# A change to a kernel

A Trainium2 kernel in raw Bass. Each change is traced through the code before it is run; then its result is given, and at the end why.

## The inputs

From the reference program:

~~~python
D_MODEL = 1024
BATCH = 1
SEQ = 256
DEPTH = 1
HEAD_DIM = 64
N_HEADS_MOBA = 8
N_HEADS_SB = 8
D_MOBA = N_HEADS_MOBA * HEAD_DIM
D_SB = N_HEADS_SB * HEAD_DIM
MOBA_BLOCK = 256
MOBA_TOP_K = 3
Q_CHUNK = 128
ROPE_THETA = 500000.0
ROPE_DIM = HEAD_DIM // 4
D_FF = 2816
FFN_RES = 0.5
EPS = 1e-6
D_IN = 3 * D_MOBA + 3 * D_SB + 2 * D_MODEL
NEG = -1e30
N_HEADS_FOX = 8
N_HEADS_DSA = 8
N_IDX_HEADS = 8
IDX_DIM = 64
TOPK_MAX = 256
Q_BLOCK = 128
N_BUCKETS = 32
MAX_DISTANCE = 128
NEG_INF = -1e30
FOX_W = N_HEADS_FOX * HEAD_DIM
DSA_W = N_HEADS_DSA * HEAD_DIM
IDX_Q_W = N_IDX_HEADS * IDX_DIM
IN_SPLITS = (FOX_W, FOX_W, FOX_W, N_HEADS_FOX,
             DSA_W, HEAD_DIM, HEAD_DIM,
             IDX_Q_W, IDX_DIM, N_IDX_HEADS,
             D_MODEL, D_MODEL)
IN_WIDTH = 3 * FOX_W + N_HEADS_FOX + DSA_W + 2 * HEAD_DIM + IDX_Q_W + IDX_DIM + N_IDX_HEADS + 2 * D_MODEL
_drawn_inputs = setup_inputs
def setup_inputs(seed=0):
    out = dict(first_inputs(seed))
    for name, value in second_inputs(seed + 1).items():
        if name != "x":
            out[name + "_2"] = value
    return out
def setup_inputs(seed=0):
    import zlib
    import numpy as np
    out = dict(_drawn_inputs(seed))
    spreads = {}
    factors = {'b_gate': 8.0,
     'ffn1_norm_2': 4.404,
     'mix_norm_2': 3.404,
     'b_forget_2': 41.151,
     'fox_q_norm_2': 8.0,
     'fox_k_norm_2': 8.0,
     'dsa_q_norm_2': 8.0,
     'dsa_k_norm_2': 8.0,
     'ffn2_norm_2': 7.235,
     'rel_bias_2': 3.108}
    for name, (base, spread) in spreads.items():
        noise = np.random.default_rng([zlib.crc32(name.encode()), seed]).standard_normal(out[name].shape)
        drawn = base * np.exp(spread * noise) if base else spread * noise
        out[name] = __import__('jax').numpy.asarray(drawn.astype(out[name].dtype))
    for name, factor in factors.items():
        out[name] = (out[name] * factor).astype(out[name].dtype)
    return out
~~~

## The kernel

This version passes the check below. Parts that the changes do not touch are left out, as marked.

~~~python
from contextlib import ExitStack
import concourse.bass as bass
from concourse import mybir
F32 = mybir.dt.float32
F32R = mybir.dt.float32r
I32 = mybir.dt.int32
ALU = mybir.AluOpType
ACT = mybir.ActivationFunctionType
AX_X = mybir.AxisListType.X
P = 128
SEQ = 256
DM = 1024
FF = 2816
HD = 64
NH = 8
HW = NH * HD
KC = DM // P
TT = SEQ // P
NB = 512
CH = 256
NCH = FF // CH
EPS = 1e-6
NEG = -1e30
TOPK = min(256, SEQ // 4)
SC = 384
SLOTS = 4
# ... lines 27 to 31 left out
BASE = {}
# ... lines 33 to 35 left out
    BASE[_ph] = _n
# ... lines 37 to 40 left out
PREP_OF = {"F0": 0, "M0": 1, "F1": 2, "F2": 3, "M1": 4, "F3": 5}
NARROW = BASE["M1"] + 2
NW = 208
# ... lines 44 to 50 left out
PHASES = ("F0", "M0", "F1", "F2", "M1", "F3")
STEPS = [(ph, i, us) for ph in PHASES for i, us in enumerate(steps_of(ph))]
def next_units(phase, i):
    n = next(k for k, s in enumerate(STEPS) if s[:2] == (phase, i)) + 1
    return STEPS[n][2] if n < len(STEPS) else []
# ... lines 56 to 82 left out
        for slot, kind, what in items_of(b):
# ... lines 84 to 112 left out
LAST_SLOT = 48
INV_FREQ = [500000.0 ** (-k * 2.0 / 16) for k in range(8)]
C_ID, C_CAUSAL, C_PAST, C_GE, C_ONE, C_LE, C_END = 0, 128, 512, 896, 1024, 1152, 1280
def build(nc, a, out):
    ctx = ExitStack()
    with ctx:
        def sb(name, shape, dt=F32):
            return ctx.enter_context(nc.sbuf_tensor(name, shape, dt))
        def sem(name):
            return ctx.enter_context(nc.semaphore(name))
        bank = [ctx.enter_context(nc.psum_tensor(f"bank{i}", [P, NB], F32)) for i in range(8)]
# ... lines 124 to 127 left out
        xg = sb("xg", [P, TT, DM])
        xT_hi = sb("xT_hi", [P, KC, SEQ], F32R)
        xT_lo = sb("xT_lo", [P, KC, SEQ], F32R)
        gain = [sb(f"gain{i}", [P, DM]) for i in range(2)]
        gate = sb("gate", [P, TT, 2 * DM])
        const = sb("const", [P, C_END])
# ... lines 134 to 139 left out
        def mb(name, shape, dt=F32):
            return mix.enter_context(nc.sbuf_tensor(name, shape, dt))
# ... lines 142 to 151 left out
        with late:
            kT_b = late.enter_context(nc.sbuf_tensor("kT_b", [P, HW // P, SEQ], F32))
# ... lines 154 to 158 left out
        index, work = gate[:, 1, DM:DM + SC], gate[:, 0, DM:DM + SC]
# ... lines 160 to 167 left out
        ss = cols(14)
        rstd = cols(14)
        nv, ny, nt = cols(16), cols(16), cols(16)
# ... lines 171 to 176 left out
        lgt = cols(16)
        m8 = cols(16)
        ngt = cols(2)
        freq = cols(8)
        cosr = cols(16)
        sinr = cols(16)
        posf = cols(2)
        bfor = cols(8)
        posi = sb("posi", [P, 2], I32)
        nyi = sb("nyi", [P, 16], I32)
# ... lines 187 to 199 stand in the diff
        x_turned = sem("x_turned")
        xT_hi_done = sem("xT_hi_done")
        xT_lo_done = sem("xT_lo_done")
        squared = sem("squared")
        rstd_done = sem("rstd_done")
# ... lines 205 to 234 left out
        mT_lo = sem("mT_lo")
        logf = sem("logf")
        lnf = sem("lnf")
        vrow_mm = sem("vrow_mm")
        vrow_sb = sem("vrow_sb")
        vrow_out = sem("vrow_out")
        table_in = sem("table_in")
        b_row_in = [sem("b_row_in0"), sem("b_row_in1")]
        pos_in = sem("pos_in")
        freq_set = sem("freq_set")
        ang_done = sem("ang_done")
        sin_done = sem("sin_done")
# ... lines 247 to 250 left out
        ident = const[:, C_ID:C_ID + P]
# ... lines 252 to 256 left out
        bias_rows = nc.dram_tensor("bias_rows", [NH, P, SC], F32).ap()
# ... lines 258 to 264 left out
        gains = ["ffn1_norm", "mix_norm", "ffn2_norm", "final_norm",
                 "ffn1_norm_2", "mix_norm_2", "ffn2_norm_2"]
# ... lines 267 to 275 stand in the diff
            return bank[2 + 2 * tt + n] if ph[0] == "F" else bank[2 * n + tt]
        def wait_quarter(eng, ph, q):
            if ph[0] == "F":
                if q < 3:
                    eng.wait_ge(tile_done, TILES[ph] + NCH + q + 1)
                else:
                    eng.wait_ge(unit_used, BASE[ph] + FFN_UNITS)
            elif q % 2 == 0:
                eng.wait_ge(tile_done, TILES[ph] + PROJ + 4 + q // 2 + 1)
            else:
                eng.wait_ge(unit_used, BASE[ph] + MIX_UNITS - 2 + 2 * (q // 2))
        def wait_chunk(eng, ph, j, tt):
            if tt == 0:
                eng.wait_ge(tile_done, TILES[ph] + j + 1)
            else:
                eng.wait_ge(unit_used, BASE[ph] + 2 * j + 2)
        def head_bank(it):
            return bank[6 + it.m % 2]
# ... lines 294 to 301 stand in the diff
            def put(u, dst, src):
                sp.dma_start(dst, src).then_inc(raw_in[u % SLOTS], 16)
            def load_gate_up(f, c, hf, u, i=0, k=0):
                free(u, i, k)
                slot = raw[u % SLOTS][:].rearrange("p (k n) -> p k n", k=4)
# ... lines 307 to 309 left out
            def load_rows(w, u, r0, rows, c0, width):
                free(u)
                slot = raw[u % SLOTS][:, 0:rows * width].rearrange("p (k n) -> p k n", k=rows)
# ... lines 313 to 316 left out
            def load_narrow(u, hf):
                free(u)
                slot = raw[u % SLOTS][:, 0:4 * NW].rearrange("p (k n) -> p k n", k=4)
# ... lines 320 to 323 left out
            for ph in PHASES:
                u0 = BASE[ph]
                if ph[0] == "F":
# ... lines 327 to 332 stand in the diff
                        load_gate_up(f, 1, 1, u0 + 3)
                        load_gate_up(f, 2, 0, u0 + 4)
                        load_gate_up(f, 2, 1, u0 + 5)
                        first = 3
                    else:
                        first = 1
# ... lines 339 to 359 left out
            for q, (tt, n) in enumerate(Q_FFN):
                sp.wait_ge(gained, 4 * 7 + q + 1)
                sp.dma_start(out[0, tt * P:(tt + 1) * P, n * NB:(n + 1) * NB],
                             x[:, tt, n * NB:(n + 1) * NB]).then_inc(stored, 16)
# ... lines 364 to 391 stand in the diff
                            pool.wait_ge(evac_dve, 2 * (g - 1))
                        pool.dma_start(b_row[g % 2][:], a["b_gate"][g * NB:(g + 1) * NB].partition_broadcast(P))\
                            .then_inc(b_row_in[g % 2], 16)
# ... lines 395 to 400 stand in the diff
                            pool.dma_start(hg[r * HD:(r + 1) * HD, k:k + 1],
                                           a[name].rearrange("(d o) -> d o", o=1)).then_inc(mix_in, 16)
                    pool.dma_start(bfor, a["b_forget_2"].partition_broadcast(P)).then_inc(mix_in, 16)
        MIX_IN = 16 * 10
        @block.scalar
        def _(act):
            chain = [0]
            def link(ins):
                chain[0] += 1
                ins.then_inc(act_chain, 1)
                act.wait_ge(act_chain, chain[0])
            def split_hi(u, i=0, k=0):
                n = 4 * NW if u in (NARROW, NARROW + 1) else UNIT
                act.wait_ge(raw_in[u % SLOTS], landed(u) + 16 * DMAS * (k // SLOTS) * i)
# ... lines 415 to 433 stand in the diff
                        act.wait_ge(tile_done, TILES[ph] + c + 2 * i + 1)
                    else:
                        act.wait_ge(unit_used, BASE[ph] + 2 * c + 2 + 4 * i)
                    g = GAIN_OF[ph]
                    act.activation(gsil[tt], bank[2 * (c % 2) + tt][:, 0:CH], ACT.Silu,
                                   scale=rstd[:, 2 * g + tt:2 * g + tt + 1]).then_inc(silu_done, 1)
            def hidden_hi(ph, c, i=0):
                act.wait_ge(h_turned, NCH * FFN_OF[ph] + c + 2 * i + 1)
                act.activation(hT_hi[:, bass.ds(2 * c + 4 * i, 2), :],
# ... lines 443 to 451 stand in the diff
                        silu(ph, j, i)
                        split_hi(u0 + 4 + 2 * j, i, 4)
                        hidden_hi(ph, j, i)
                        split_hi(u0 + 5 + 2 * j, i, 4)
                for s in range(NCH, NCH + 6):
# ... lines 457 to 459 left out
                    for u in us[:1]:
                        split_hi(u)
                    if s == NCH:
# ... lines 463 to 472 stand in the diff
                    def mv(dst, src, last=False):
                        ins = act.activation(dst, src, ACT.Copy, scale=r(tt))
                        if last:
                            ins.then_inc(evac_act, 1)
                    if j == 0:
                        act.wait_ge(rstd_done, g + 1)
                    for tt in range(TT):
                        src = bank[2 * (j % 2) + tt]
# ... lines 481 to 561 left out
                for slot in range(LAST_SLOT):
# ... lines 563 to 591 left out
                    if slot == 42:
                        act.wait_ge(gated if b == 1 else evac_dve, 8)
# ... lines 594 to 622 stand in the diff
        @block.vector
        def _(dve):
            chain = [0]
            def link(ins):
                chain[0] += 1
                ins.then_inc(dve_chain, 1)
                dve.wait_ge(dve_chain, chain[0])
            def split_lo(u, i=0, k=0):
                n = 4 * NW if u in (NARROW, NARROW + 1) else UNIT
                dve.wait_ge(hi_done, u + k * i + 1)
# ... lines 633 to 676 stand in the diff
                    dve.wait_ge(silu_done, 2 * NCH * FFN_OF[ph] + 2 * c + tt + 1 + 4 * i)
                    dve.scalar_tensor_tensor(hs[c % 2][tt], bank[2 * (c % 2) + tt][:, CH:2 * CH],
                                             rstd[:, 2 * g + tt:2 * g + tt + 1], gsil[tt],
                                             ALU.mult, ALU.mult).then_inc(h_done, 1)
            def hidden_lo(ph, c, i=0):
                dve.wait_ge(hT_hi_done, NCH * FFN_OF[ph] + c + 2 * i + 1)
                k = bass.ds(2 * c + 4 * i, 2)
                dve.tensor_tensor(hT_lo[:, k, :], bank[6 + c % 2][:].rearrange("p (k t) -> p k t", k=2),
# ... lines 685 to 693 stand in the diff
                        split_lo(u0 + 4 + 2 * j, i, 4)
                        hidden_lo(ph, j, i)
                        split_lo(u0 + 5 + 2 * j, i, 4)
                for s in range(NCH, NCH + 6):
# ... lines 698 to 700 left out
                    for u in us[:1]:
                        split_lo(u)
                    if s == NCH:
# ... lines 704 to 709 stand in the diff
                v = hss[:, 0:TT * n].rearrange("p (t h) -> p t h", t=TT)
                link(dve.tensor_reduce(v, tmp.rearrange("p t (h d) -> p t h d", d=HD), AX_X, ALU.add))
                link(rsqrt(hss[:, 0:TT * n], hss[:, 0:TT * n], TT * n, 1.0 / HD))
                for tt in range(TT):
                    ins = dve.tensor_tensor(dst[:, tt, :].rearrange("p (h d) -> p h d", d=HD),
                                            src[:, tt, :].rearrange("p (h d) -> p h d", d=HD),
                                            hss[:, tt * n:(tt + 1) * n].rearrange("p (h o) -> p h o", o=1)
                                            .to_broadcast([P, n, HD]), ALU.mult)
                return ins
# ... lines 719 to 725 stand in the diff
                    v = xg[:].rearrange("p t (h d) -> p t h d", d=HD)
                    tmp = y[1][:].rearrange("p t (k h d) -> p t k h d", k=4, d=8)
                    for tt in range(TT):
# ... lines 729 to 737 left out
                        dve.tensor_tensor(x2, t[2], t[3], ALU.add).then_inc(rows_ready, 1)
# ... lines 739 to 831 left out
                def top_round(k):
                    for tt, c in ((0, slice(0, P)), (1, slice(P, SC))):
                        src = index if k == 0 else work
# ... lines 835 to 853 left out
                def y_turned(it):
                    br, tt = it.what
                    dve.wait_ge(y_hi, 4 * b + 2 * br + tt + 1)
                    t = slice(tt * P, (tt + 1) * P)
# ... lines 858 to 865 stand in the diff
                            dve.wait_ge(unit_used, BASE[ph] + 20 + 2 * br + n + 1)
                        if q == 0:
                            dve.wait_ge(sigmoid, 2 * b + br + 1)
                        c = slice(n * NB, (n + 1) * NB)
                        gt = gate[:, tt, br * DM + n * NB:br * DM + (n + 1) * NB]
                        dst = xg[:, tt, c] if br == 0 else gt
                        ins = dve.tensor_tensor(dst, gt, bank[2 * n + tt][:], ALU.mult)
                        if br == 1:
                            link(ins)
                            ins = dve.tensor_tensor(xg[:, tt, c], xg[:, tt, c], gt, ALU.add)
                        ins.then_inc(merged, 1)
                rounds = {21 + k: k for k in range(TOPK // 8)}
                for slot in range(LAST_SLOT):
# ... lines 879 to 914 left out
                    if q in (0, 2):
                        for u in next_units(ph, j)[q // 2:q // 2 + 1]:
# ... lines 917 to 974 stand in the diff
                wait_quarter(dve, "F3", q)
                dve.scalar_tensor_tensor(x[:, tt, c], acc_bank("F3", tt, n)[:], 0.5, x[:, tt, c],
                                         ALU.mult, ALU.add).then_inc(gained, 1)
        @block.tensor
        def _(pe):
# ... lines 980 to 986 left out
            def four(u, tt, dst, k0, first, last, n=NB):
                for k4 in range(4):
                    mh, ml = rows(u, n, k4, 0, n)
# ... lines 990 to 1013 stand in the diff
                    for k in range(2):
                        ins = pe.transpose(bank[6 + c % 2][:, k * SEQ + tt * P:k * SEQ + (tt + 1) * P],
# ... lines 1016 to 1024 stand in the diff
                        turn_hidden(ph, j, i)
                        chunk(ph, 1 + j, 1, i)
                for d in range(NCH):
                    u = BASE[ph] + 2 * NCH + d
# ... lines 1029 to 1034 stand in the diff
                                      hT_hi, hT_lo, mh, ml, d == 0 and k == 0, d == NCH - 1 and k == 1)
                        if d == NCH - 1 and q < 3:
                            m.then_inc(tile_done, 1)
# ... lines 1038 to 1047 stand in the diff
                        pe.wait_ge(read_sem(was), was.read)
                    return bank[4 + it.i % 2]
# ... lines 1050 to 1124 left out
                def head(it):
# ... lines 1126 to 1135 left out
                    pe.matmul(O[:, HD:P], w[:, SEQ:SC], v[:, 1, :], start=False, stop=True).then_inc(head_out, 1)
                def y_turn(it):
                    br, tt = it.what
                    last = max(t.m for t in HEADS if t.b == b and (t.what[0] in ("moba", "fox")) == (br == 0))
                    pe.wait_ge(head_read, last + 1)
                    S = score_bank(it)
# ... lines 1142 to 1149 stand in the diff
                    if j == 0:
                        pe.wait_ge(xT_lo_done, 4 * PREP_OF[ph] + quarters(ph).index((tt, hf)) + 1)
                    if j >= 2 and hf == 0 and tt == 0:
                        if j - 2 < 6:
                            pe.wait_ge(evac_act, 12 * b + 2 * (j - 1))
                        elif b == 0:
                            pe.wait_ge(evac_dve, 2 * (j - 7))
                        else:
                            pe.wait_ge(gated, 2 * (j - 7))
                    m = four(u, tt, bank[2 * (j % 2) + tt][:, 0:n], 4 * hf, hf == 0, hf == 1, n)
                    if tt == 1:
                        m.then_inc(unit_used, 1)
                    elif hf == 1:
                        m.then_inc(tile_done, 1)
                def branch(br, q):
                    n, tt = divmod(q, 2)
                    u = u0 + 20 + 2 * br + n
                    pe.wait_ge(lo_done, u + 1)
                    ty = [t for t in ITEMS[b] if t.kind == "TY" and t.what == (br, tt)][0]
                    pe.wait_ge(read_d, ty.read)
                    if br == 0:
                        pe.wait_ge(gated if b else evac_dve, 8)
                    else:
# ... lines 1173 to 1182 stand in the diff
                        d = slot - it.slot
                        if (it.kind == "SM" and d == SM_AT["out"]) or (it.kind == "SB" and d == SB_AT["out"]):
# ... lines 1185 to 1190 left out
                            turn(it)
                        if it.kind in ("SM", "SB", "IX") and d == 0:
# ... lines 1193 to 1223 stand in the diff
                else:
                    mixer(int(ph[1]))
# ... lines 1226 to 1232 left out
def constants():
# ... lines 1234 to 1243 left out
    onehot = (np.arange(32)[:, None] == bucket[None, :]).astype(np.float32)
# ... lines 1245 to 1251 left out
    consts, onehot = constants()
# ... lines 1253 to 1263 left out
~~~

## The check

Each version is built for the chip and then run in the instruction-level simulator with its race detector on. The run must end, and the outputs must be finite and agree with the reference within bounds. A version can fail by a data race, a semaphore race, a deadlock, NaN or inf, wrong values, a read of memory that it has not written, or a refusal by the build. The simulator fills memory that was never written with NaN and refuses most reads of bytes that still belong to an earlier tile. The race detector takes semaphore waits and drains, with what follows from them, as order. Queue order serves between TensorE's matmuls and transposes, except in the row-tile case below; on another engine it does not order a compute instruction's write after an earlier compute instruction's read, whatever the distance. It also counts as data races, when nothing orders them, two engines on one PSUM bank and 32-partition quadrant, reads included; two matmuls from different row tiles of one tiling mode into one bank and quadrant; and two Pool instructions in which different Q7 cores both read or both write the same 16 partitions, the cores being counted from each operand's start partition. A wait on an engine's compute instruction covers its earlier compute instructions. Most reads of SBUF or PSUM bytes last written under another tensor's name are refused, padding included.

## Change 1, to the kernel above

~~~diff
--- before.py
+++ after.py
@@ -187,13 +187,16 @@
         ki = sb("ki", [P, 16], I32)
         hs = [[gate[:, 1, DM + (2 * i + t) * CH:DM + (2 * i + t + 1) * CH] for t in range(TT)] for i in range(2)]
         gsil = [gate[:, 0, DM + t * CH:DM + (t + 1) * CH] for t in range(TT)]
-        onehot = gate[:, 1, 0:SC]
+        onehot = gate[0:32, 1, 0:SC]
+        gain_zf = gate[:, 1, 0:DM]
+        lag_rows = gate[0:NH, 1, SC:2 * SC]
         raw_in = [sem(f"raw_in{i}") for i in range(SLOTS)]
         hi_done = sem("hi_done")
         lo_done = sem("lo_done")
         unit_used = sem("unit_used")
         tile_done = sem("tile_done")
-        x_in = sem("x_in")
+        x_in = [sem("x_in0"), sem("x_in1")]
+        ident_in = sem("ident_in")
         const_in = sem("const_in")
         gain_in = sem("gain_in")
         gained = sem("gained")
@@ -267,9 +270,11 @@
         GAIN_OF = {"F0": 0, "M0": 1, "F1": 2, "Z": 3, "F2": 4, "M1": 5, "F3": 6}
         Q_FFN = [(0, 0), (0, 1), (1, 0), (1, 1)]
         Q_MIX = [(0, 0), (1, 0), (0, 1), (1, 1)]
-        PREV = {"M0": "F0", "F1": "M0", "F2": "F1", "M1": "F2", "F3": "M1"}
+        PREV = dict(zip(PHASES[1:], PHASES))
+        NEXT = dict(zip(PHASES, PHASES[1:]))
+        EARLY = {"M0": 1, "F1": 2, "F2": 1, "M1": 1, "F3": 2}
         def quarters(ph):
-            return Q_MIX if ph in ("F1", "F3") else Q_FFN
+            return Q_MIX if ph in ("F0", "F1", "F3") else Q_FFN
         def turn_banks(ph):
             return [4, 5, 6, 7] if ph in ("F0", "F1", "F3") else [0, 1, 6, 7]
         def acc_bank(ph, tt, n):
@@ -294,8 +299,10 @@
         block = ctx.enter_context(nc.Block())
         @block.sync
         def _(sp):
-            sp.dma_start(x[:, 0, :], a["x"][0, 0:P, :]).then_inc(x_in, 16)
-            sp.dma_start(x[:, 1, :], a["x"][0, P:SEQ, :]).then_inc(x_in, 16)
+            def load_x(n):
+                c = slice(n * NB, (n + 1) * NB)
+                for tt in range(TT):
+                    sp.dma_start(x[:, tt, c], a["x"][0, tt * P:(tt + 1) * P, c]).then_inc(x_in[n], 16)
             def free(u, i=0, k=0):
                 if u >= SLOTS:
                     sp.wait_ge(lo_done, u + k * i - SLOTS + 1)
@@ -327,6 +334,8 @@
                     f = FFN_OF[ph]
                     for c in range(1):
                         for hf in range(2):
+                            if ph == "F0":
+                                load_x(hf)
                             load_gate_up(f, c, hf, u0 + 2 * c + hf)
                     if ph == "F0":
                         load_gate_up(f, 1, 0, u0 + 2)
@@ -364,28 +373,24 @@
             sp.wait_ge(stored, 16 * 4)
         @block.gpsimd
         def _(pool):
-            pool.dma_start(gain[0][:], a[gains[0]].partition_broadcast(P)).then_inc(gain_in, 16)
-            pool.dma_start(const[:], a["consts"]).then_inc(const_in, 16)
-            pool.dma_start(onehot[0:32, :], a["onehot"]).then_inc(table_in, 16)
-            pool.dma_start(lgt[0:32, 0:NH], a["rel_bias_2"]).then_inc(table_in, 16)
+            pool.dma_start(const[:, P:], a["consts"][:, P:]).then_inc(const_in, 16)
             for t in range(TT):
                 pool.dma_start(posi[:, t:t + 1], a["positions"][0, t * P:(t + 1) * P]
                                .rearrange("(p o) -> p o", o=1)).then_inc(pos_in, 16)
             for k in range(8):
                 m = nc.gpsimd.memset(freq[:, k:k + 1], INV_FREQ[k])
             m.then_inc(freq_set, 1)
-            for g in range(2):
-                pool.wait_ge(vrow_sb, 4 * g + 4)
-                src = gate[:, 0, 0:4 * SC] if g == 0 else gate[:, 1, SC:5 * SC]
-                pool.dma_start(bias_rows[4 * g:4 * g + 4].rearrange("h p c -> p h c"),
-                               src.rearrange("p (h c) -> p h c", h=4)).then_inc(vrow_out, 16)
-            pool.wait_ge(vrow_out, 32)
+            pool.dma_start(onehot, a["onehot"]).then_inc(table_in, 16)
+            pool.dma_start(lgt[0:32, 0:NH], a["rel_bias_2"]).then_inc(table_in, 16)
             for m in range(1, 7):
-                pool.wait_ge(gain_in, 16 * m)
                 if m >= 2:
-                    pool.wait_ge(gained, 4 * (m - 1))
+                    pool.wait_ge(gain_in, 16 * (m - 1))
+                    pool.wait_ge(gained, 4 * (5 if m == 5 else m - 1))
                 pool.dma_start(gain[m % 2][:], a[gains[m]].partition_broadcast(P)).then_inc(gain_in, 16)
                 if m == 1:
+                    pool.wait_ge(vrow_sb, 1)
+                    pool.dma_start(bias_rows, lag_rows.rearrange("h (o c) -> h o c", o=1).to_broadcast([NH, P, SC]))\
+                        .then_inc(vrow_out, 16)
                     pool.wait_ge(unit_used, BASE["F0"] + FFN_UNITS)
                     for g in range(4):
                         if g >= 2:
@@ -395,6 +400,7 @@
                 if m == 5:
                     pool.wait_ge(unit_used, BASE["F2"] + FFN_UNITS)
                     skew = bass.AP(bias_rows.tensor, P - 1, [[SC - 1, P], [P * SC, NH], [1, SEQ]])
+                    pool.wait_ge(vrow_out, 16)
                     pool.dma_start(toep[:], skew).then_inc(mix_in, 16)
                     for k, name in enumerate(("fox_q_norm_2", "fox_k_norm_2", "dsa_q_norm_2", "dsa_k_norm_2")):
                         for r in range(2):
@@ -415,19 +421,29 @@
                 if u >= SLOTS:
                     act.wait_ge(unit_used, u + k * i - SLOTS + 1)
                 act.activation(w_hi[u % SLOTS][:, 0:n], raw[u % SLOTS][:, 0:n], ACT.Copy).then_inc(hi_done, 1)
-            def prep(ph):
-                p = PREP_OF[ph]
-                for q, (tt, n) in enumerate(quarters(ph)):
-                    act.wait_ge(x_turned, 4 * p + q + 1)
+            def turned_hi(ph, qs):
+                for q in qs:
+                    tt, n = quarters(ph)[q]
+                    act.wait_ge(x_turned, 4 * PREP_OF[ph] + q + 1)
                     act.activation(xT_hi[:, 4 * n:4 * n + 4, tt * P:(tt + 1) * P],
                                    bank[turn_banks(ph)[q]][:].rearrange("p (k t) -> p k t", k=4),
                                    ACT.Copy).then_inc(xT_hi_done, 1)
-                square(GAIN_OF[ph])
-            def square(g):
+            def square(g, after):
                 for tt in range(TT):
-                    act.wait_ge(gained, 4 * (g + 1) if g != 3 else 13)
-                    act.activation(gate[:, tt, 0:DM], x[:, tt, :], ACT.Square,
+                    act.wait_ge(gained, after[tt])
+                    if 2 * g + tt > 0:
+                        act.wait_ge(squared, 2 * g + tt)
+                    act.activation(gate[:, 0, 0:DM], x[:, tt, :], ACT.Square,
                                    accum_out=ss[:, 2 * g + tt:2 * g + tt + 1]).then_inc(squared, 1)
+            def squares(ph):
+                g = GAIN_OF[ph]
+                if ph == "F2":
+                    square(3, (14, 16))
+                    square(4, (18, 20))
+                elif quarters(ph) == Q_MIX:
+                    square(g, (4 * g + 3, 4 * g + 4))
+                else:
+                    square(g, (4 * g + 2, 4 * g + 4))
             def silu(ph, c, i=0):
                 for tt in range(TT):
                     if tt == 0:
@@ -443,9 +459,16 @@
                                bank[6 + c % 2][:].rearrange("p (k t) -> p k t", k=2), ACT.Copy).then_inc(hT_hi_done, 1)
             def ffn(ph):
                 u0 = BASE[ph]
-                prep(ph)
-                for u in next_units(ph, 0):
-                    split_hi(u)
+                if ph == "F0":
+                    split_hi(u0)
+                    turned_hi(ph, (0, 1))
+                    split_hi(u0 + 1)
+                    turned_hi(ph, (2, 3))
+                else:
+                    turned_hi(ph, range(4))
+                split_hi(u0 + 2)
+                squares(ph)
+                split_hi(u0 + 3)
                 act.wait_ge(rstd_done, GAIN_OF[ph] + 1)
                 with act.Fori(0, (NCH - 1) // 2) as i:
                     for j in range(2):
@@ -463,10 +486,18 @@
                         hidden_hi(ph, NCH - 1)
                     for u in us[1:]:
                         split_hi(u)
+                    if ph == "F0" and s == NCH + 1:
+                        act.wait_ge(vrow_mm, 1)
+                        act.activation(lag_rows, bank[1][0:NH, 0:SC], ACT.Copy).then_inc(vrow_sb, 1)
+                    if ph == "F0" and s == NCH + 2:
+                        act.wait_ge(ang_done, 1)
+                        act.activation(sinr, sinr, ACT.Sin).then_inc(sin_done, 1)
+                        act.activation(cosr, cosr, ACT.Sin).then_inc(sin_done, 1)
             def mixer(b):
                 ph = ("M0", "M1")[b]
                 g = GAIN_OF[ph]
-                prep(ph)
+                turned_hi(ph, range(4))
+                squares(ph)
                 def r(tt):
                     return rstd[:, 2 * g + tt:2 * g + tt + 1]
                 def evac(j):
@@ -594,29 +625,21 @@
                         for br in range(2):
                             act.activation(gate[:, :, br * DM:(br + 1) * DM], gate[:, :, br * DM:(br + 1) * DM],
                                            ACT.Sigmoid).then_inc(sigmoid, 1)
-                for u in next_units(ph, 12)[:]:
-                    split_hi(u)
+                late_units = next_units(ph, 12)
                 for q, (tt, n) in enumerate(Q_MIX):
                     act.wait_ge(m_turned, 4 * b + q + 1)
                     act.activation(xT_hi[:, 4 * n:4 * n + 4, tt * P:(tt + 1) * P],
                                    bank[4 + q][:].rearrange("p (k t) -> p k t", k=4), ACT.Copy).then_inc(mT_hi, 1)
+                    if tt == 1:
+                        split_hi(late_units[n])
                 for u in next_units(ph, 13):
                     split_hi(u)
-            for g in range(2):
-                for h in range(4):
-                    act.wait_ge(vrow_mm, 4 * g + h + 1)
-                    dst = gate[:, 0, h * SC:(h + 1) * SC] if g == 0 else gate[:, 1, (h + 1) * SC:(h + 2) * SC]
-                    act.activation(dst, bank[h][:, 0:SC], ACT.Copy).then_inc(vrow_sb, 1)
-            act.wait_ge(ang_done, 1)
-            act.activation(sinr, sinr, ACT.Sin).then_inc(sin_done, 1)
-            act.activation(cosr, cosr, ACT.Sin).then_inc(sin_done, 1)
-            for u in STEPS[0][2]:
-                split_hi(u)
-            act.wait_ge(vrow_out, 32)
+            act.dma_start(gain[0][:, 0:NB], a[gains[0]][0:NB].partition_broadcast(P)).then_inc(x_in[0], 16)
+            act.dma_start(ident, a["consts"][:, 0:P]).then_inc(ident_in, 16)
+            act.dma_start(gain[0][:, NB:], a[gains[0]][NB:].partition_broadcast(P)).then_inc(x_in[1], 16)
             ffn("F0")
             mixer(0)
             ffn("F1")
-            square(3)
             ffn("F2")
             mixer(1)
             ffn("F3")
@@ -633,44 +656,78 @@
                 s = u % SLOTS
                 dve.tensor_tensor(w_lo[s][:, 0:n], raw[s][:, 0:n], w_hi[s][:, 0:n], ALU.subtract).then_inc(lo_done, 1)
             def rsqrt(dst, src, n, mean):
-                link(dve.tensor_scalar(nv[:, 0:n], src, mean, EPS, ALU.mult, ALU.add))
-                link(dve.tensor_scalar(nyi[:, 0:n], nv[:, 0:n].bitcast(I32), 1, None, ALU.logical_shift_right))
-                link(dve.tensor_scalar(nyi[:, 0:n], nyi[:, 0:n], -1.0, float(0x5F3759DF), ALU.mult, ALU.add))
-                y0 = nyi[:, 0:n].bitcast(F32)
-                for k in range(4):
-                    y1 = dst if k == 3 else ny[:, 0:n]
-                    link(dve.tensor_tensor(nt[:, 0:n], y0, y0, ALU.mult))
-                    link(dve.tensor_tensor(nt[:, 0:n], nt[:, 0:n], nv[:, 0:n], ALU.mult))
-                    link(dve.tensor_scalar(nt[:, 0:n], nt[:, 0:n], -0.5, 1.5, ALU.mult, ALU.add))
-                    ins = dve.tensor_tensor(y1, y0, nt[:, 0:n], ALU.mult)
-                    if k < 3:
+                v, t, y0 = nv[:, 0:n], nt[:, 0:n], nyi[:, 0:n]
+                link(dve.tensor_scalar(v, src, mean, EPS, ALU.mult, ALU.add))
+                link(dve.tensor_scalar(y0, v.bitcast(I32), 1, None, ALU.logical_shift_right))
+                dve.tensor_scalar(v, v, -0.5, None, ALU.mult)
+                link(dve.tensor_scalar(y0, y0, -1.0, float(0x5F3759DF), ALU.mult, ALU.add))
+                y0 = y0.bitcast(F32)
+                for k in range(3):
+                    y1 = dst if k == 2 else ny[:, 0:n]
+                    link(dve.tensor_tensor(t, y0, y0, ALU.mult))
+                    link(dve.tensor_tensor(t, t, v, ALU.mult))
+                    ins = dve.scalar_tensor_tensor(y1, t, 1.5, y0, ALU.add, ALU.mult)
+                    if k < 2:
                         link(ins)
                     y0 = y1
                 return ins
-            def residual(ph, scale):
+            def residual(ph, q):
                 prev = PREV.get(ph)
+                g = 3 if ph == "F2" else GAIN_OF[ph]
+                tt, n = quarters(ph)[q]
+                c = slice(n * NB, (n + 1) * NB)
+                if prev:
+                    wait_quarter(dve, prev, q)
+                    link(dve.scalar_tensor_tensor(x[:, tt, c], acc_bank(prev, tt, n)[:],
+                                                  1.0 if prev[0] == "M" else 0.5, x[:, tt, c], ALU.mult, ALU.add))
+                w = gain_zf if ph == "F2" else gain[g % 2][:]
+                dve.tensor_tensor(xg[:, tt, c], x[:, tt, c], w[:, c], ALU.mult).then_inc(gained, 1)
+            def turned_lo(ph, q):
+                tt, n = quarters(ph)[q]
+                dve.wait_ge(xT_hi_done, 4 * PREP_OF[ph] + q + 1)
+                t = slice(tt * P, (tt + 1) * P)
+                dve.tensor_tensor(xT_lo[:, 4 * n:4 * n + 4, t],
+                                  bank[turn_banks(ph)[q]][:].rearrange("p (k t) -> p k t", k=4),
+                                  xT_hi[:, 4 * n:4 * n + 4, t], ALU.subtract).then_inc(xT_lo_done, 1)
+            def seam(ph):
                 g = GAIN_OF[ph]
-                dve.wait_ge(gain_in, 16 * (g + 1))
-                for q, (tt, n) in enumerate(quarters(ph)):
-                    c = slice(n * NB, (n + 1) * NB)
-                    if prev and ph != "F2":
-                        wait_quarter(dve, prev, q)
-                        link(dve.scalar_tensor_tensor(x[:, tt, c], acc_bank(prev, tt, n)[:], scale, x[:, tt, c],
-                                                      ALU.mult, ALU.add))
-                    dve.tensor_tensor(xg[:, tt, c], x[:, tt, c], gain[g % 2][:, c], ALU.mult).then_inc(gained, 1)
-            def prep(ph):
-                p, g = PREP_OF[ph], GAIN_OF[ph]
-                for q, (tt, n) in enumerate(quarters(ph)):
-                    dve.wait_ge(xT_hi_done, 4 * p + q + 1)
-                    t = slice(tt * P, (tt + 1) * P)
-                    dve.tensor_tensor(xT_lo[:, 4 * n:4 * n + 4, t],
-                                      bank[turn_banks(ph)[q]][:].rearrange("p (k t) -> p k t", k=4),
-                                      xT_hi[:, 4 * n:4 * n + 4, t], ALU.subtract).then_inc(xT_lo_done, 1)
-                rms(g)
+                if g:
+                    dve.wait_ge(gain_in, 16 * g)
+                if ph == "F2":
+                    link(dve.tensor_tensor(gain_zf, gain[1][:], gain[0][:], ALU.mult))
+                if ph == "F0":
+                    for h in range(2):
+                        dve.wait_ge(x_in[h], 16 * 3)
+                        residual(ph, 2 * h)
+                        residual(ph, 2 * h + 1)
+                        split_lo(h)
+                        turned_lo(ph, 2 * h)
+                        turned_lo(ph, 2 * h + 1)
+                    return
+                order = ("r0", "r1", "r2", "l0", "l1", "r3", "l2", "l3") if quarters(ph) == Q_MIX else \
+                        ("r0", "r1", "l0", "r2", "l1", "r3", "l2", "l3")
+                for what in order:
+                    (residual if what[0] == "r" else turned_lo)(ph, int(what[1]))
             def rms(g):
                 dve.wait_ge(squared, 2 * (g + 1))
                 rsqrt(rstd[:, 2 * g:2 * g + 2], ss[:, 2 * g:2 * g + 2], 2, 1.0 / DM).then_inc(rstd_done, 1)
                 dve.wait_ge(rstd_done, g + 1)
+            def two_norms():
+                r3, r4 = rstd[:, 6:8], rstd[:, 8:10]
+                for tt in range(TT):
+                    dve.wait_ge(squared, 6 + tt + 1)
+                    dve.tensor_tensor(x[:, tt, :], x[:, tt, :], gain[1][:], ALU.mult).then_inc(gained, 2)
+                rms(3)
+                dve.wait_ge(squared, 10)
+                link(dve.tensor_tensor(ss[:, 8:10], ss[:, 8:10], r3, ALU.mult))
+                link(dve.tensor_tensor(ss[:, 8:10], ss[:, 8:10], r3, ALU.mult))
+                link(rsqrt(r4, ss[:, 8:10], 2, 1.0 / DM))
+                dve.tensor_tensor(r4, r4, r3, ALU.mult).then_inc(rstd_done, 1)
+                dve.wait_ge(rstd_done, 5)
+            def scale_x():
+                for tt in range(TT):
+                    ins = dve.tensor_scalar(x[:, tt, :], x[:, tt, :], rstd[:, 6 + tt:7 + tt], None, ALU.mult)
+                link(ins)
             def hidden(ph, c, i=0):
                 g = GAIN_OF[ph]
                 for tt in range(TT):
@@ -685,9 +742,13 @@
                                   hT_hi[:, k, :], ALU.subtract).then_inc(hT_lo_done, 1)
             def ffn(ph):
                 u0 = BASE[ph]
-                prep(ph)
-                for u in next_units(ph, 0):
-                    split_lo(u)
+                seam(ph)
+                split_lo(u0 + 2)
+                if ph == "F2":
+                    two_norms()
+                else:
+                    rms(GAIN_OF[ph])
+                split_lo(u0 + 3)
                 with dve.Fori(0, (NCH - 1) // 2) as i:
                     for j in range(2):
                         hidden(ph, j, i)
@@ -704,6 +765,24 @@
                         hidden_lo(ph, NCH - 1)
                     for u in us[1:]:
                         split_lo(u)
+                    if ph == "F0" and s == NCH + 1:
+                        angles()
+                    if ph == "F2" and s == NCH + 1:
+                        scale_x()
+            def angles():
+                dve.wait_ge(pos_in, 32)
+                dve.wait_ge(freq_set, 1)
+                link(dve.tensor_copy(posf, posi[:]))
+                for tt in range(TT):
+                    ins = dve.tensor_scalar(sinr[:, 8 * tt:8 * tt + 8], freq, posf[:, tt:tt + 1], None, ALU.mult)
+                link(ins)
+                link(dve.tensor_scalar(ki[:], sinr, 0.15915494309189535, None, ALU.mult))
+                link(dve.tensor_copy(cosr, ki[:]))
+                for part in (-6.28125, -0.0019350051879882812, -3.0199159819567953e-07):
+                    link(dve.scalar_tensor_tensor(sinr, cosr, part, sinr, ALU.mult, ALU.add))
+                link(dve.tensor_scalar(sinr, sinr, 3.1415925, -3.1415925, ALU.min, ALU.max))
+                link(dve.scalar_tensor_tensor(cosr, sinr, -1.0, sinr, ALU.mult, ALU.max))
+                dve.tensor_scalar(cosr, cosr, -1.0, 1.5707963267948966, ALU.mult, ALU.add).then_inc(ang_done, 1)
             def head_norm(src, dst, n):
                 tmp = gate[:, :, 3 * NB:3 * NB + n * HD]
                 link(dve.tensor_tensor(tmp, src, src, ALU.mult))
@@ -719,7 +798,9 @@
             def mixer(b):
                 ph = ("M0", "M1")[b]
                 g = GAIN_OF[ph]
-                prep(ph)
+                seam(ph)
+                rms(g)
+                dve.wait_ge(const_in, 16)
                 def rotate():
                     dve.wait_ge(evac_act, 4)
                     dve.wait_ge(sin_done, 2)
@@ -858,8 +939,9 @@
                     k = slice(4 * br, 4 * br + 4)
                     dve.tensor_tensor(xT_lo[:, k, t], bank[4 + it.i % 2][:].rearrange("p (k t) -> p k t", k=4),
                                       xT_hi[:, k, t], ALU.subtract).then_inc(read_d, 1)
-                def merge(br):
-                    for q, (tt, n) in enumerate(Q_MIX):
+                def merge(br, qs=range(4)):
+                    for q in qs:
+                        tt, n = Q_MIX[q]
                         if tt == 0:
                             dve.wait_ge(tile_done, TILES[ph] + PROJ + 2 * br + n + 1)
                         else:
@@ -917,58 +999,29 @@
                             split_lo(u)
                     if slot == 45:
                         merge(0)
-                for u in next_units(ph, 12):
-                    split_lo(u)
-                merge(1)
-                for q, (tt, n) in enumerate(Q_MIX):
+                def merged_lo(q):
+                    tt, n = Q_MIX[q]
                     dve.wait_ge(mT_hi, 4 * b + q + 1)
                     t = slice(tt * P, (tt + 1) * P)
                     dve.tensor_tensor(xT_lo[:, 4 * n:4 * n + 4, t],
                                       bank[4 + q][:].rearrange("p (k t) -> p k t", k=4),
                                       xT_hi[:, 4 * n:4 * n + 4, t], ALU.subtract).then_inc(mT_lo, 1)
+                late_units = next_units(ph, 12)
+                merge(1, (0, 1))
+                merged_lo(0)
+                merged_lo(1)
+                merge(1, (2, 3))
+                split_lo(late_units[0])
+                merged_lo(2)
+                merged_lo(3)
+                split_lo(late_units[1])
                 for u in next_units(ph, 13):
                     split_lo(u)
-            dve.wait_ge(pos_in, 32)
-            dve.wait_ge(freq_set, 1)
-            link(dve.tensor_copy(posf, posi[:]))
-            for tt in range(TT):
-                ins = dve.tensor_scalar(sinr[:, 8 * tt:8 * tt + 8], freq, posf[:, tt:tt + 1], None, ALU.mult)
-            link(ins)
-            link(dve.tensor_scalar(ki[:], sinr, 0.15915494309189535, None, ALU.mult))
-            link(dve.tensor_copy(cosr, ki[:]))
-            for part in (-6.28125, -0.0019350051879882812, -3.0199159819567953e-07):
-                link(dve.scalar_tensor_tensor(sinr, cosr, part, sinr, ALU.mult, ALU.add))
-            link(dve.tensor_scalar(sinr, sinr, 3.1415925, -3.1415925, ALU.min, ALU.max))
-            link(dve.scalar_tensor_tensor(cosr, sinr, -1.0, sinr, ALU.mult, ALU.max))
-            dve.tensor_scalar(cosr, cosr, -1.0, 1.5707963267948966, ALU.mult, ALU.add).then_inc(ang_done, 1)
-            dve.wait_ge(x_in, 32)
-            residual("F0", 0.5)
-            for u in STEPS[0][2]:
-                split_lo(u)
             ffn("F0")
-            residual("M0", 0.5)
             mixer(0)
-            residual("F1", 1.0)
             ffn("F1")
-            dve.wait_ge(gain_in, 16 * 4)
-            for q, (tt, n) in enumerate(Q_FFN):
-                c = slice(n * NB, (n + 1) * NB)
-                wait_quarter(dve, "F1", q)
-                ins = dve.scalar_tensor_tensor(x[:, tt, c], acc_bank("F1", tt, n)[:], 0.5, x[:, tt, c],
-                                               ALU.mult, ALU.add)
-            ins.then_inc(gained, 1)
-            rms(3)
-            dve.wait_ge(rstd_done, 4)
-            for tt in range(TT):
-                ins = dve.scalar_tensor_tensor(x[:, tt, :], x[:, tt, :], rstd[:, 6 + tt:7 + tt], gain[1][:],
-                                               ALU.mult, ALU.mult)
-            ins.then_inc(gained, 3)
-            dve.wait_ge(gained, 16)
-            residual("F2", 0.5)
             ffn("F2")
-            residual("M1", 0.5)
             mixer(1)
-            residual("F3", 1.0)
             ffn("F3")
             for q, (tt, n) in enumerate(Q_FFN):
                 c = slice(n * NB, (n + 1) * NB)
@@ -990,24 +1043,42 @@
                     m = three(dst, lambda z, k=k0 + k4: z[:, k, tt * P:(tt + 1) * P], xT_hi, xT_lo, mh, ml,
                               first and k4 == 0, last and k4 == 3)
                 return m
-            def prep(ph):
-                p = PREP_OF[ph]
-                for q, (tt, n) in enumerate(quarters(ph)):
-                    pe.wait_ge(gained, 4 * GAIN_OF[ph] + q + 1)
-                    for k in range(4):
-                        ins = pe.transpose(bank[turn_banks(ph)[q]][:, k * P:(k + 1) * P],
-                                           xg[:, tt, n * NB + k * P:n * NB + (k + 1) * P], ident)
-                    ins.then_inc(x_turned, 1)
-            def chunk(ph, c, hf, i=0, first=False):
-                u = BASE[ph] + 2 * c + hf
-                pe.wait_ge(lo_done, u + 1 + 4 * i)
+            def turn_x(ph, q):
+                tt, n = quarters(ph)[q]
+                pe.wait_ge(gained, 4 * (3 if ph == "F2" else GAIN_OF[ph]) + q + 1)
+                for k in range(4):
+                    ins = pe.transpose(bank[turn_banks(ph)[q]][:, k * P:(k + 1) * P],
+                                       xg[:, tt, n * NB + k * P:n * NB + (k + 1) * P], ident)
+                ins.then_inc(x_turned, 1)
+            def begin(ph, batch):
+                if ph == "F0":
+                    for hf in range(2):
+                        turn_x(ph, 2 * hf)
+                        turn_x(ph, 2 * hf + 1)
+                        batch(0, hf)
+                        batch(1, hf)
+                    return
+                turn_x(ph, EARLY[ph])
+                batch(0, 0)
+                for q in range(EARLY[ph] + 1, 4):
+                    turn_x(ph, q)
+                batch(0, 1)
+                batch(1, 0)
+                batch(1, 1)
+            def chunk_tile(ph, c, hf, tt, i=0):
+                m = four(BASE[ph] + 2 * c + hf, tt, bank[2 * (c % 2) + tt][:], 4 * hf, hf == 0, hf == 1)
+                if tt == 1:
+                    m.then_inc(unit_used, 1)
+                elif hf == 1:
+                    m.then_inc(tile_done, 1)
+            def first_chunk(ph, tt, hf):
+                pe.wait_ge(lo_done, BASE[ph] + hf + 1)
+                pe.wait_ge(xT_lo_done, 4 * PREP_OF[ph] + quarters(ph).index((tt, hf)) + 1)
+                chunk_tile(ph, 0, hf, tt)
+            def chunk(ph, c, hf, i=0):
+                pe.wait_ge(lo_done, BASE[ph] + 2 * c + hf + 1 + 4 * i)
                 for tt in range(TT):
-                    if first:
-                        pe.wait_ge(xT_lo_done, 4 * PREP_OF[ph] + quarters(ph).index((tt, hf)) + 1)
-                    m = four(u, tt, bank[2 * (c % 2) + tt][:], 4 * hf, hf == 0, hf == 1)
-                    if tt == 0 and hf == 1:
-                        m.then_inc(tile_done, 1)
-                m.then_inc(unit_used, 1)
+                    chunk_tile(ph, c, hf, tt, i)
             def turn_hidden(ph, c, i=0):
                 for tt in range(TT):
                     pe.wait_ge(h_done, 2 * NCH * FFN_OF[ph] + 2 * c + tt + 1 + 4 * i)
@@ -1016,9 +1087,7 @@
                                            hs[c % 2][tt][:, k * P:(k + 1) * P], ident)
                 ins.then_inc(h_turned, 1)
             def ffn(ph):
-                prep(ph)
-                chunk(ph, 0, 0, first=True)
-                chunk(ph, 0, 1, first=True)
+                begin(ph, lambda tt, hf: first_chunk(ph, tt, hf))
                 with pe.Fori(0, (NCH - 1) // 2) as i:
                     for j in range(2):
                         chunk(ph, 1 + j, 0, i)
@@ -1029,6 +1098,8 @@
                     pe.wait_ge(lo_done, u + 1)
                     pe.wait_ge(hT_lo_done, NCH * FFN_OF[ph] + d + 1)
                     for q, (tt, n) in enumerate(Q_FFN):
+                        if d == NCH - 1 and q == 3 and ph in NEXT:
+                            turn_x(NEXT[ph], 0)
                         for k in range(2):
                             mh, ml = rows(u, DM, k, n * NB)
                             m = three(acc_bank(ph, tt, n)[:], lambda z: z[:, 2 * d + k, tt * P:(tt + 1) * P],
@@ -1038,10 +1109,16 @@
                     m.then_inc(unit_used, 1)
                     if d == 0:
                         turn_hidden(ph, NCH - 1)
+                    if ph == "F0" and d == 1:
+                        pe.wait_ge(table_in, 32)
+                        pe.matmul(bank[1][0:NH, 0:SC], lgt[0:32, 0:NH], onehot, start=True, stop=True)\
+                            .then_inc(vrow_mm, 1)
             def mixer(b):
                 ph = ("M0", "M1")[b]
                 u0 = BASE[ph]
-                prep(ph)
+                if b == 0:
+                    pe.wait_ge(const_in, 16)
+                    pe.wait_ge(vrow_sb, 1)
                 def score_bank(it):
                     if it.i >= 2:
                         was = FLAT[it.i - 2]
@@ -1142,8 +1219,7 @@
                     for k in range(4):
                         ins = pe.transpose(S[:, k * P:(k + 1) * P], y[br][:, tt, k * P:(k + 1) * P], ident)
                     ins.then_inc(scored, 1)
-                def project(j, q):
-                    hf, tt = divmod(q, 2)
+                def project(j, hf, tt):
                     u = u0 + 2 * j + hf
                     pe.wait_ge(lo_done, u + 1)
                     n = NB if proj_at[b][j] is not None else NW
@@ -1173,10 +1249,11 @@
                         pe.wait_ge(merged, 8 * b + q + 1)
                     m = four(u, tt, bank[2 * n + tt][:], 4 * br, True, True)
                     m.then_inc(unit_used if tt else tile_done, 1)
-                for slot in range(LAST_SLOT):
+                begin(ph, lambda tt, hf: project(0, hf, tt))
+                for slot in range(4, LAST_SLOT):
                     j, q = divmod(slot, 4)
                     if j < PROJ:
-                        project(j, q)
+                        project(j, q // 2, q % 2)
                     elif slot < 44:
                         branch(0, q)
                     for it in ITEMS[b]:
@@ -1193,31 +1270,38 @@
                             scores(it)
                         if it.kind == "TY" and d == 0:
                             y_turn(it)
-                for q in range(4):
-                    branch(1, q)
-                for q, (tt, n) in enumerate(Q_MIX):
+                def turn_merged(q):
+                    tt, n = Q_MIX[q]
                     pe.wait_ge(merged, 8 * b + 4 + q + 1)
                     for k in range(4):
                         ins = pe.transpose(bank[4 + q][:, k * P:(k + 1) * P],
                                            xg[:, tt, n * NB + k * P:n * NB + (k + 1) * P], ident)
                     ins.then_inc(m_turned, 1)
-                for n in range(2):
-                    for hf in range(2):
-                        u = u0 + 24 + 2 * n + hf
-                        pe.wait_ge(lo_done, u + 1)
-                        for tt in range(TT):
-                            pe.wait_ge(mT_lo, 4 * b + Q_MIX.index((tt, hf)) + 1)
-                            m = four(u, tt, bank[2 * n + tt][:], 4 * hf, hf == 0, hf == 1)
-                            if tt == 0 and hf == 1:
-                                m.then_inc(tile_done, 1)
+                def output(n, hf, tt):
+                    u = u0 + 24 + 2 * n + hf
+                    pe.wait_ge(lo_done, u + 1)
+                    pe.wait_ge(mT_lo, 4 * b + Q_MIX.index((tt, hf)) + 1)
+                    m = four(u, tt, bank[2 * n + tt][:], 4 * hf, hf == 0, hf == 1)
+                    if tt == 1:
                         m.then_inc(unit_used, 1)
-            pe.wait_ge(table_in, 32)
-            for h in range(NH):
-                if h >= 4:
-                    pe.wait_ge(vrow_sb, h - 3)
-                pe.matmul(bank[h % 4][:, 0:SC], lgt[0:32, h:h + 1].to_broadcast([32, P]), onehot[0:32, :],
-                          start=True, stop=True).then_inc(vrow_mm, 1)
-            pe.wait_ge(const_in, 16)
+                    elif hf == 1:
+                        m.then_inc(tile_done, 1)
+                for q in range(3):
+                    branch(1, q)
+                turn_merged(0)
+                turn_merged(1)
+                branch(1, 3)
+                output(0, 0, 0)
+                turn_merged(2)
+                turn_merged(3)
+                output(0, 0, 1)
+                for n, hf in ((0, 1), (1, 0), (1, 1)):
+                    output(n, hf, 0)
+                    if (n, hf) == (1, 1):
+                        turn_x(NEXT[ph], 0)
+                        turn_x(NEXT[ph], 1)
+                    output(n, hf, 1)
+            pe.wait_ge(ident_in, 16)
             for ph in PHASES:
                 if ph[0] == "F":
                     ffn(ph)
~~~

### Trace

1. The hunks, in order.
- Names: `onehot` becomes `gate[0:32,1,0:SC]`; `gain_zf` is `gate[:,1,0:DM]`; `lag_rows` is `gate[0:8,1,384:768]`; `x_in` splits in two and `ident_in` is new.
- Tables: F0 takes Q_MIX; NEXT and EARLY appear.
- SP: x loads by column halves between the first weight units.
- Pool: gain 0 leaves; the eight bias matrices become one [8, 384] row set, broadcast by one DMA into `bias_rows`; the wait on `vrow_out` moves to m == 5.
- ACT: `turned_hi`, `square` in `gate[:,0,0:DM]` only, `squares`, the lag copy, the Sin calls at a later step, late splits between merged quarters, and three start-up DMAs; `act.wait_ge(vrow_out, 32)` goes.
- DVE: a shorter `rsqrt`, `seam`, `two_norms`, `scale_x`, `angles`, and a split `merge(1)`.
- PE: `turn_x`, `begin`, one lag matmul into bank 1, turns of the next phase begun before the old one ends, and an interleaved mixer tail.

2. Start-up. `x_in[h]` gets two SP DMAs and one ACT DMA, 48 in all, and DVE waits for `16 * 3`, the full sum. Half h of x and half h of `gain[0]` have therefore landed before `residual`. The identity has its own `ident_in`; the remaining constants are awaited through `const_in` by PE and DVE in the mixer. F0 order: PE turns quarters 0 and 1, whose (tt, n) are (0,0) and (1,0); DVE does r0, r1, `split_lo(0)`, l0, l1; PE then runs `batch(0,0)` and `batch(1,0)`. No circular wait appears.

3. `gained` counts. F0 ends at 4, M0 at 8, F1 at 12. The F2 seam uses g = 3, giving 13 to 16. `two_norms` adds 2 and 2, reaching 20, met by `square(4, (18, 20))`. M1 gives 21 to 24, F3 25 to 28, and the output waits for `4 * 7 + q + 1`. Squares under Q_MIX need tt 0 after the third quarter: `4 * g + 3`. Under Q_FFN it is `4 * g + 2`. Both fit.

4. Gain buffers. `gain_in` reaches 16m for vector m, and DVE waits for 16g. m = 2 overwrites `gain[0]` after gained 4; m = 3 overwrites `gain[1]` after 8; m = 4 overwrites `gain[0]` after 12. m = 5 replaces `gain[1]` only after 20, which follows both reads of it in `two_norms`. m = 6 also waits for 20, after `gain_zf` was formed. The waits close this.

5. Arithmetic. `rsqrt` holds v as -0.5·v and forms (t + 1.5)·y, the same Newton step, three times. The unlinked multiply on v is covered by the next `link`, on the shift result, since a wait on an instruction covers earlier ones. `two_norms`: x·g is squared, its sum is multiplied twice by r3, and r4 is then multiplied by r3. With `gain_zf` as the product of both gains, xg·r4 is the doubly normed value. x gets its r3 factor in `scale_x`, before M1 adds to it. In `two_norms` each overwrite of x follows `squared` 7 or 8. The values hold.

6. Lag matmul in F0. Is bank 1 free at d == 1? Chunk 10 used banks 0 and 1; `turn_hidden(ph, NCH - 1)` at d == 0 waits for both `h_done`, after the ACT and DVE reads. Accumulators lie in banks 2 to 5. lhsT [32, 8] by onehot [32, 384] fills `bank[1][0:8, 0:384]`. Square no longer touches `gate[:,1]`, so `onehot` is intact. The ACT copy waits for `vrow_mm`. The early turn for M0 takes bank 0, and bank 1 is turned only after `pe.wait_ge(vrow_sb, 1)`. Unit 23, needed for d == 1, is split in the last loop trip (5 + 2 + 16 = 23), so ACT's wait for `vrow_mm` blocks nothing PE needs. Clean.

7. Early turns. At d == 10, before q == 3, PE waits for r0 of the next phase, which needs `tile_done` of quarter 0 from PE, already issued. DVE's r0, r1, l0, r2 sequence never precedes what PE can supply. Mixer to F1: turns 0 and 1 precede `output(1, 1, 1)`. They replace xT blocks 0:4, whereas that output reads blocks 4:8. r1 needs unit_used at BASE + 26, given by `output(0, 1, 1)`. Banks 4 and 5 were read before the mT_lo waits already passed. It closes.

8. Mixer tail. Turning merged quarters 0 and 1 before `branch(1, 3)` replaces xT blocks 0:4, but the branch reads 4:8. Quarters 2 and 3 are turned after it. Output bank 0 is overwritten after merged +5 and bank 1 after +6; banks 2 and 3 come after +7 and +8. The second late unit waits, if it is unit 27, for unit_used 24, which `branch(1, 3)` gives before `turn_merged(3)`. No cycle is found. PE's slots 0 to 3 no longer visit ITEMS; their slots are left out, so nothing is concluded there.

9. `lag_rows` after its copy. ACT writes `gate[0:8,1,384:768]` and raises `vrow_sb`. Pool then issues `pool.dma_start(bias_rows, lag_rows...)` with `.then_inc(vrow_out, 16)`. Who waits for that read of SBUF to finish? The removed lines held two waits for 32: Pool's, before its gain loop, and ACT's, before `ffn("F0")`. The only wait added is `pool.wait_ge(vrow_out, 16)` under m == 5, after F2 has ended.

10. Does anything overwrite those bytes sooner? In M0 the gate projections fill `gate`. The sigmoid reads `gate[:, :, br * DM:(br + 1) * DM]` after evac_dve 8, so both tt rows over all 2048 columns are written by then. DVE writes the first 512-column piece of tt 1, including 384:512 on partitions 0 to 7, and 512:768 follows. The exact write line is left out, but the eight evacuations and the sigmoid range leave no other source for gate values.

11. Could another wait carry the order? DVE may wait for `b_row_in`, whose DMA Pool issues later on the same queue. The Trainium skill's DMA page says the ordering an author has is the completion semaphore, and that the same queue or engine is no substitute. PE's `vrow_sb` wait orders ACT's copy, not the DMA's later read. Pool's wait for unit_used F0 and its waits for evac_dve come after the DMA's issue, not its completion. `gain_in` tracks other DMAs. A hidden wait for the old 32 could not be met by the single increment of 16, so it offers no rescue. The DMA's read and DVE's write to the same SBUF bytes stay unordered, even if in time the small DMA ends long before.

12. DRAM side: the skewed read of `bias_rows` has its wait for 16 just before it, so that pair is ordered.

13. Weighing. Counts, banks and arithmetic close. The remaining fault is the missing completion wait between the DMA reading `lag_rows` and M0's gate writes. Timing would hide it in the values, but a detector based on waits should report it in mixer 0. The doubt is whether the detector takes Pool's later DMA completion as covering an earlier one. The forecast is a data race.

Verdict before the run: it fails with a data race (chance of passing: 40 in 100).

### Result

The version passed the check.

## Why change 1 passed

A near version deadlocked:

~~~text
DeadlockException: Deadlock detected!
simulate(): machine quiescent with 27 timeline(s) still parked — deadlock:
  core 0 I-1034: parked on SemWait { wait: SyncWait { sync_type: semaphore, id: 106, ant_name: Some("unit_used"), wait_mode: sem_ge_imm, wait_value: Some(57), wait_reg: None }, receive_overhead_ns: 8 }
  core 0 I-2305: parked on SemWait { wait: SyncWait { sync_type: semaphore, id: 104, ant_name: Some("hi_done"), wait_mode: sem_ge_imm, wait_value: Some(61), wait_reg: None }, receive_overhead_ns: 7 }
[cut]
~~~

From that version to this one:

~~~diff
--- before.py
+++ after.py
@@ -626,10 +626,11 @@
                             act.activation(gate[:, :, br * DM:(br + 1) * DM], gate[:, :, br * DM:(br + 1) * DM],
                                            ACT.Sigmoid).then_inc(sigmoid, 1)
-                for u in next_units(ph, 12)[:]:
-                    split_hi(u)
+                late_units = next_units(ph, 12)
                 for q, (tt, n) in enumerate(Q_MIX):
                     act.wait_ge(m_turned, 4 * b + q + 1)
                     act.activation(xT_hi[:, 4 * n:4 * n + 4, tt * P:(tt + 1) * P],
                                    bank[4 + q][:].rearrange("p (k t) -> p k t", k=4), ACT.Copy).then_inc(mT_hi, 1)
+                    if tt == 1:
+                        split_hi(late_units[n])
                 for u in next_units(ph, 13):
                     split_hi(u)
@@ -999,6 +1000,4 @@
                     if slot == 45:
                         merge(0)
-                for u in next_units(ph, 12):
-                    split_lo(u)
                 def merged_lo(q):
                     tt, n = Q_MIX[q]
@@ -1008,8 +1007,13 @@
                                       bank[4 + q][:].rearrange("p (k t) -> p k t", k=4),
                                       xT_hi[:, 4 * n:4 * n + 4, t], ALU.subtract).then_inc(mT_lo, 1)
-                for h in range(2):
-                    merge(1, (2 * h, 2 * h + 1))
-                    merged_lo(2 * h)
-                    merged_lo(2 * h + 1)
+                late_units = next_units(ph, 12)
+                merge(1, (0, 1))
+                merged_lo(0)
+                merged_lo(1)
+                merge(1, (2, 3))
+                split_lo(late_units[0])
+                merged_lo(2)
+                merged_lo(3)
+                split_lo(late_units[1])
                 for u in next_units(ph, 13):
                     split_lo(u)
~~~

The place most likely to break is the mixer tail. PE now runs `turn_merged(0)` and `turn_merged(1)` before `branch(1, 3)`. With FFN_UNITS 33, BASE["M0"] is 33 and the late units are 59 and 60. `split_hi(60)` waits for unit_used 57, which only `branch(1, 3)` (unit 56) gives.

In the near version ACT made both late splits before any merged copy, and DVE ran `split_lo` for both before `merge(1, ...)`. That forms this cycle:
- ACT waits for unit_used 57.
- DVE waits in `split_lo(60)` for hi_done 61.
- PE waits in `turn_merged(0)` for `merged`, which DVE has not given, so `branch(1, 3)` is never reached.

The message prints the 57 and the 61. PE's wait is in the cut part and follows from the code.

Here `merge(1, (0, 1))` comes first. On ACT, `split_hi(late_units[n])` follows the copy with `tt == 1`. Unit 59 then needs unit_used 56, from `branch(1, 1)`. Unit 60 comes after m_turned 4, hence after `branch(1, 3)`. On DVE `split_lo(late_units[1])` follows `merged_lo(3)`. The rule is that each engine runs its waits in program order, and the cycle comes from the code and the message.

On a chip. No chip run of this version is shown, and a pass in the simulator leaves that open.

The trace in hindsight. Step 11 went wrong. It dismissed Pool's later `b_row` DMAs because one queue does not order DMAs. A wait on `b_row_in` likely covers the read of the `lag_rows` DMA, which is issued before it on the same queue. The run names no pair.

The Trainium skill's DMA page warns of an earlier write not having landed. It also says that a later completion on one engine's queue means the earlier descriptor has finished reading, and this hazard is a read followed by an overwrite. The `b_row` DMA spans 128 partitions, so by the page's rule it uses all 16 engines. Step 9 lists the `vrow_out` waits correctly; step 13 rests on step 11's mistake.

Step 8 had unit_used 24 and `branch(1, 3)` right. It closed "No cycle is found" without walking DVE's `split_lo(late_units[...])` against `merge(1, ...)`, the order that decides the deadlock.

To carry over. When PE work is interleaved with turns that need another engine's results, walk each engine's in-order waits for the slot-reusing splits against the PE instruction that frees the slot. For a DMA's read followed by an overwrite, check whether a later awaited DMA on the same queue already covers the read before calling a race.
